# A change to a kernel

A Trainium2 kernel in Tile. Each change is traced through the code before it is run; then its result is given, and at the end why.

## The inputs

From the reference program:

~~~python
D_MODEL = 1024
BATCH = 1
SEQ = 256
DEPTH = 2
MIX_WIDTH = D_MODEL
SGU_CHUNK = 128
SGU_WIDTH = MIX_WIDTH // 2
SGU_GROUPS = 4
SGU_GROUP_DIM = SGU_WIDTH // SGU_GROUPS
ATT_WIDTH = MIX_WIDTH - SGU_WIDTH
ATT_HEAD_DIM = 64
ATT_HEADS = ATT_WIDTH // ATT_HEAD_DIM
IDX_HEADS = 4
IDX_HEAD_DIM = 64
TOPK_MAX = 256
ROPE_THETA = 500000.0
ROPE_FRACTION = 4
D_FF = 2816
Q_BLOCK = 128
RMS_EPS = 1e-6
N_MOD = 9
OFF_SGU_U = 0
OFF_SGU_V = OFF_SGU_U + SGU_WIDTH
OFF_Q = OFF_SGU_V + SGU_WIDTH
OFF_K = OFF_Q + ATT_WIDTH
OFF_V = OFF_K + ATT_WIDTH
OFF_IQ = OFF_V + ATT_WIDTH
OFF_IK = OFF_IQ + IDX_HEADS * IDX_HEAD_DIM
OFF_IW = OFF_IK + IDX_HEAD_DIM
PROJ_WIDTH = OFF_IW + IDX_HEADS
kernel_name = "hymba_gmlp_dsa_macaron_adaln"
_drawn_inputs = setup_inputs
def setup_inputs(seed: int = 0) -> dict:
    key = jax.random.key(seed)
    ks = jax.random.split(key, 24)
    f32 = jnp.float32
    L, D = DEPTH, D_MODEL
    def nrm(k, shape, scale):
        return jax.random.normal(k, shape, f32) * scale
    x = jax.random.normal(ks[0], (BATCH, SEQ, D), f32)
    c = jax.random.normal(ks[1], (BATCH, D), f32)
    positions = (jnp.arange(SEQ, dtype=jnp.int32)[None, :]
                 + jax.random.randint(ks[2], (BATCH, 1), 0, 4096, dtype=jnp.int32))
    return {
        "x": x,
        "c": c,
        "positions": positions,
        "ada_w": nrm(ks[3], (L, D, N_MOD * D), 0.5 * D ** -0.5),
        "ada_b": nrm(ks[4], (L, N_MOD * D), 0.01),
        "norm_ffn1": 1.0 + nrm(ks[5], (L, D), 0.02),
        "ffn1_w_in": nrm(ks[6], (L, D, 2 * D_FF), D ** -0.5),
        "ffn1_w_out": nrm(ks[7], (L, D_FF, D), D_FF ** -0.5),
        "norm_mix": 1.0 + nrm(ks[8], (L, D), 0.02),
        "mix_w_in": nrm(ks[9], (L, D, PROJ_WIDTH), D ** -0.5),
        "sgu_w": nrm(ks[10], (L, SGU_GROUPS, SGU_CHUNK, SGU_CHUNK), SGU_CHUNK ** -0.5),
        "sgu_b": 1.0 + nrm(ks[11], (L, SGU_GROUPS, SGU_CHUNK), 0.02),
        "mix_w_out": nrm(ks[12], (L, MIX_WIDTH, D), MIX_WIDTH ** -0.5),
        "norm_ffn2": 1.0 + nrm(ks[13], (L, D), 0.02),
        "ffn2_w_in": nrm(ks[14], (L, D, 2 * D_FF), D ** -0.5),
        "ffn2_w_out": nrm(ks[15], (L, D_FF, D), D_FF ** -0.5),
        "final_norm": 1.0 + nrm(ks[16], (D,), 0.02),
    }
def setup_inputs(seed=0):
    import zlib
    import numpy as np
    out = dict(_drawn_inputs(seed))
    spreads = {}
    factors = {'ada_b': 3.614,
     'norm_ffn1': 8.0,
     'norm_mix': 5.031,
     'sgu_b': 8.0,
     'norm_ffn2': 8.0,
     'final_norm': 2.866}
    for name, (base, spread) in spreads.items():
        noise = np.random.default_rng([zlib.crc32(name.encode()), seed]).standard_normal(out[name].shape)
        drawn = base * np.exp(spread * noise) if base else spread * noise
        out[name] = __import__('jax').numpy.asarray(drawn.astype(out[name].dtype))
    for name, factor in factors.items():
        out[name] = (out[name] * factor).astype(out[name].dtype)
    return out
~~~

## The kernel

This version passes the check below.

~~~python
import math
from contextlib import ExitStack
import concourse.bass as bass
import concourse.tile as tile
from concourse import mybir
from concourse.masks import make_identity
from concourse._compat import with_exitstack
F32 = mybir.dt.float32
F32R = mybir.dt.float32r
I32 = mybir.dt.int32
AF = mybir.ActivationFunctionType
ALU = mybir.AluOpType
AX = mybir.AxisListType
P = 128
D = 1024
KD = D // P
DFF = 2816
KF = DFF // P
DEPTH = 2
EPS = 1e-6
NB = 11
LEADJ = 8
LAG = 6
NRAW = 8
HOLD = 3
TAIL = 3
VX = 188
ADA_D = 8
D_EVP = 0
D_V = 0
D_V2 = 0
D_K = 0
D_Q = 0
D_SC = 12
EV_D = 1
TR_D = 3
MA0 = 8
MA1 = 30
NG = 4
GW = D // NG
SJ = D // (2 * GW)
AMIX = 0
PEJ = 4
RED_ACT = 1
SCOL = 3
SPUMP = 0
FA0 = 20
FA1 = 66
NSRAW = 8
NV = 2
GAP = 0
VA1 = 5
VA2 = 1
VA3 = 4
VB1 = 5
VB2 = 0
F0 = 14
F1 = 62
ADA0_ACT = 1
COL_D = 2
YH = 2
TRL = 5
XPOS = 0
WLEAD = 0
U_IT = 7
U_KT = 10
U_QT = 14
U_S = 16
U_PT = 21
U_PV = 25
U_SG = 18
U_SO = 22
U_TA = 23
U_EA = 23
U_V = 23
U_SC = 20
U_PE = 23
U_VA = 16
TKS = 2
U_KE = 9
U_QE = 12
PQ = 1
SQ_D = 1
NEG = -3.0e38
TAKEN = -3.2e38
BIG = 1.0e30
INV_FREQ = [1.0, 0.1939227432012558, 0.03760603070259094, 0.007292664609849453,
            0.0014142135623842478, 0.00027424818836152554, 5.3182957344688475e-05,
            1.0313385246263351e-05]
C1, C2, C3 = 6.28125, 0.0019350051879882812, 3.019916050561733e-07
PI_IN = 3.1415925
@with_exitstack
def trunk(ctx, tc, x_in, c_in, pos_in, ada_w, ada_b, norm_ffn1, ffn1_w_in, ffn1_w_out,
          norm_mix, mix_w_in, sgu_w, sgu_b, mix_w_out, norm_ffn2, ffn2_w_in, ffn2_w_out,
          final_norm, out):
    nc = tc.nc
    V, S, G, T = nc.vector, nc.scalar, nc.gpsimd, nc.tensor
    ctx.enter_context(tc.manual_schedule())
    const = ctx.enter_context(tc.tile_pool(name="const", bufs=1))
    small = ctx.enter_context(tc.tile_pool(name="small", bufs=2))
    rawp = ctx.enter_context(tc.tile_pool(name="rawp", bufs=NRAW))
    hlp = ctx.enter_context(tc.tile_pool(name="hlp", bufs=NB))
    aap = ctx.enter_context(tc.tile_pool(name="aap", bufs=2))
    vecp = ctx.enter_context(tc.tile_pool(name="vecp", bufs=NV))
    bankp = ctx.enter_context(tc.tile_pool(name="bankp", bufs=1, space=bass.MemoryType.PSUM))
    banks = [bankp.tile([P, 512], F32, name=f"bank{i}") for i in range(8)]
    def take():
        return banks.pop(0)
    def give(*ts):
        banks.extend(ts)
    def bcast_row(ap_row, n):
        return bass.AP(tensor=ap_row.tensor, offset=ap_row.offset, ap=[[0, P], [1, n]])
    ident = const.tile([P, P], F32, name="ident")
    make_identity(nc, ident)
    c_raw = const.tile([P, KD], F32, name="c_raw")
    nc.sync.dma_start(c_raw, c_in.rearrange("o (p j) -> (o p) j", p=P))
    ccol = const.tile([P, KD], F32, name="ccol")
    S.activation(ccol, c_raw, AF.Silu)
    negm = const.tile([P, 2 * P], F32, name="negm")
    V.memset(negm, 1.0)
    ones = const.tile([P, P], F32R, name="ones")
    V.tensor_copy(ones, negm[:, :P])
    mhalf = const.tile([P, 16], F32, name="mhalf")[:, :1]
    G.memset(mhalf, -0.5)
    def causal_mask():
        G.memset(negm, 0.0)
        G.affine_select(out=negm, in_=negm, pattern=[[-1, 2 * P]], compare_op=ALU.is_ge, fill=NEG,
                        base=P, channel_multiplier=1)
    posi = const.tile([P, 2], I32, name="posi")
    sbT = const.tile([P, DEPTH, 4], F32, name="sbT")
    cosT = const.tile([P, 2, 16], F32, name="cosT")
    sinT = const.tile([P, 2, 16], F32, name="sinT")
    def load_small():
        for b in range(2):
            G.dma_start(posi[:, b:b + 1], pos_in[:, b * P:(b + 1) * P].rearrange("o p -> p o"))
        for l in range(DEPTH):
            G.dma_start(sbT[:, l, :], sgu_b[l].rearrange("g t -> t g"))
    def rope_tables():
        posf = small.tile([P, 2], F32, name="posf", tag="posf")
        V.tensor_copy(posf, posi)
        yield
        invt = small.tile([P, 8], F32, name="invt", tag="invt")
        for i, f in enumerate(INV_FREQ):
            V.memset(invt[:, i:i + 1], f)
            yield
        for b in range(2):
            V.tensor_scalar(ang[:, b, :], invt, posf[:, b:b + 1], None, op0=ALU.mult)
            yield
        nf = const.tile([P, 2, 8], F32, name="nf")
        ni = const.tile([P, 2, 8], I32, name="ni")
        t2 = const.tile([P, 2, 8], F32, name="t2")
        for m in (2048.0, 1.0):
            V.tensor_scalar(nf, ang, 1.0 / (2 * math.pi * m), None, op0=ALU.mult)
            yield
            V.tensor_copy(ni, nf)
            yield
            V.tensor_copy(nf, ni)
            yield
            for cc in (C1, C2, C3):
                V.scalar_tensor_tensor(ang, nf, -cc * m, ang, op0=ALU.mult, op1=ALU.add)
                yield
        V.tensor_scalar(nf, ang, math.pi, None, op0=ALU.is_gt)
        yield
        V.tensor_scalar(t2, ang, -math.pi, None, op0=ALU.is_lt)
        yield
        V.tensor_tensor(nf, nf, t2, op=ALU.subtract)
        yield
        for cc in (C1, C2, C3):
            V.scalar_tensor_tensor(ang, nf, -cc, ang, op0=ALU.mult, op1=ALU.add)
            yield
        V.tensor_scalar(ang, ang, PI_IN, -PI_IN, op0=ALU.min, op1=ALU.max)
        yield
        S.activation(sinT[:, :, 8:16], ang, AF.Sin)
        yield
        S.activation(sinT[:, :, 0:8], ang, AF.Sin, scale=-1.0)
        yield
        V.scalar_tensor_tensor(t2, ang, -1.0, ang, op0=ALU.mult, op1=ALU.max)
        yield
        V.tensor_scalar(t2, t2, -1.0, math.pi / 2, op0=ALU.mult, op1=ALU.add)
        yield
        S.activation(cosT[:, :, 0:8], t2, AF.Sin)
        yield
        S.activation(cosT[:, :, 8:16], t2, AF.Sin)
        yield
    x = [const.tile([P, D], F32, name=f"x{b}") for b in range(2)]
    xm = [const.tile([P, D], F32, name=f"xm{b}") for b in range(2)]
    cols = const.tile([P, DEPTH, 96], F32, name="cols")
    ab = const.tile([P, DEPTH, 3, 2, KD], F32, name="ab")
    accs = [None]
    hThi = const.tile([P, 2, KD, P], F32R, name="hThi")
    hTlo = const.tile([P, 2, KD, P], F32R, name="hTlo")
    ang = const.tile([P, 2, 8], F32, name="ang")
    hT = [(hThi[:, b], hTlo[:, b]) for b in range(2)]
    seq = []
    n_w = [0]
    def add_w(src, kt, cols):
        seq.append(dict(k="w", src=src, kt=kt, cols=cols))
        n_w[0] += 1
    def add_ada(l, v, kind, scale, gn):
        return [dict(k="a", l=l, v=v, j=j, kind=kind, scale=scale, gn=gn) for j in range(KD)]
    def ffn_units(w_in, w_out):
        u = []
        chunks = [(c, 512) for c in range(0, DFF - 511, 512)]
        chunks.append((len(chunks) * 512, DFF - len(chunks) * 512))
        for c0, w in chunks:
            kt = 1024 // w
            for k0 in range(0, KD, kt):
                for off in (c0, DFF + c0):
                    u.append(dict(k="w", kt=kt, cols=w,
                                  src=w_in[k0 * P:(k0 + kt) * P, off:off + w].rearrange(
                                      "(k p) c -> p k c", p=P)))
        for k in range(KF):
            u.append(dict(k="w", kt=1, cols=D, src=w_out[k * P:(k + 1) * P, :].rearrange(
                "(k p) c -> p k c", p=P)))
        return u, chunks
    MIX_CHUNKS = [("idx", 2560 - VX, 324 + VX), ("k", 1536, 512), ("q", 1024, 512), ("va", 512, 512),
                  ("u", 0, 512), ("v", 2048, 512 - VX)]
    def mix_units(w_in, w_out):
        u = []
        for _, c0, w in MIX_CHUNKS:
            for k0 in range(0, KD, 2):
                u.append(dict(k="w", kt=2, cols=w,
                              src=w_in[k0 * P:(k0 + 2) * P, c0:c0 + w].rearrange(
                                  "(k p) c -> p k c", p=P)))
        for k in range(KD):
            u.append(dict(k="w", kt=1, cols=D, src=w_out[k * P:(k + 1) * P, :].rearrange(
                "(k p) c -> p k c", p=P)))
        return u
    def weave(us, ads, lo, hi):
        res, n = [], len(ads)
        tot = max(n // KD * (KD + GAP), 1)
        pos = [lo + (hi - lo) * (i // KD * (KD + GAP) + i % KD + GAP // 2) // tot for i in range(n)]
        ai = 0
        for i, e in enumerate(us):
            while ai < n and pos[ai] <= i:
                res.append(ads[ai])
                ai += 1
            res.append(e)
        res += ads[ai:]
        return res
    def vecs(l, names):
        r = []
        for nm in names:
            kind, i = nm[0], int(nm[1])
            gn = (norm_ffn1, norm_mix, norm_ffn2)[i - 1]
            v = (i - 1) * 3 + {"B": 0, "A": 1, "G": 2}[kind]
            r += add_ada(l, v, kind, 1.0 if i == 2 else 0.5, gn[l])
        return r
    phases = []
    names = [(l, nm) for l in range(DEPTH) for nm in ("A1", "B1", "G1", "A2", "B2", "G2", "A3", "B3", "G3")][2:]
    cuts = [VA1, VA2, VA3, VB1, VB2, len(names)]
    for l in range(DEPTH):
        u1, chunks = ffn_units(ffn1_w_in[l], ffn1_w_out[l])
        u2 = mix_units(mix_w_in[l], mix_w_out[l])
        u3, _ = ffn_units(ffn2_w_in[l], ffn2_w_out[l])
        n_f = 2 * KD // (1024 // chunks[0][1]) + KF
        phases += [("f", l, 1, n_f), ("m", l, 2, len(u2)), ("f", l, 3, n_f)]
        vl = []
        for q in range(3):
            vl.append(sum((vecs(a, [nm]) for a, nm in names[:cuts[3 * l + q]]), []))
            names = names[cuts[3 * l + q]:]
        w1 = weave(u1, vl[0], FA0 if l == 0 else F0, FA1 if l == 0 else F1)
        if l == 0:
            w0 = []
            nu = 8 // NG
            for g in range(NG):
                w0 += [dict(k="s", g=g, j0=j0) for j0 in range(0, KD, SJ)]
                if WLEAD:
                    w0 += w1[0 if g == 0 else nu * (g + 1):min(8, nu * (g + 2))]
                else:
                    w0 += w1[nu * g:nu * g + nu]
            w1 = w0 + w1[8:]
        seq += w1
        seq += weave(u2, vl[1], MA0, MA1)
        seq += weave(u3, vl[2], F0, F1)
    hold = [0]
    W = []
    ring = []
    sp, dp = [0], [0]
    n_x = [0]
    n_s, n_sd, n_r, n_rd, startp = [0], [0], [0], [0], [None]
    vec = {}
    pend = []
    def defer(n, fn):
        pend.append([n, fn])
    def item_done():
        run = []
        for p_ in pend:
            p_[0] -= 1
        run = [p_ for p_ in pend if p_[0] <= 0]
        for p_ in run:
            pend.remove(p_)
        for p_ in run:
            p_[1]()
    def flush():
        while pend:
            pend.pop(0)[1]()
    def dma_fill():
        while dp[0] < len(seq):
            e = seq[dp[0]]
            if e["k"] == "s":
                if n_s[0] - n_sd[0] >= NSRAW:
                    break
                n_s[0] += 1
            else:
                if n_r[0] - n_rd[0] >= NRAW:
                    break
                n_r[0] += 1
            if e["k"] == "s":
                t = startp[0].tile([P, D], F32, name="sraw", tag="sraw")
            else:
                t = rawp.tile([P, D], F32, name="raw", tag="raw")
            e["raw"] = t
            if n_x[0] < 2 and n_s[0] == (3, 5)[n_x[0]] or e["k"] == "w" and n_x[0] < 2:
                b = n_x[0]
                nc.sync.dma_start(x[b], x_in[0, b * P:(b + 1) * P, :])
                n_x[0] += 1
            if e["k"] == "w":
                kt, cols = e["kt"], e["cols"]
                e["view"] = t[:, :kt * cols].rearrange("p (k c) -> p k c", k=kt)
                nc.sync.dma_start(e["view"], e["src"])
            elif e["k"] == "s":
                j0, c0 = e["j0"], e["g"] * GW
                for v in range(2):
                    nc.sync.dma_start(t.rearrange("p (j v c) -> p j v c", j=SJ, v=2)[:, :, v, :],
                                      ada_w[0].rearrange("(p j) c -> p j c", j=KD)[
                                          :, j0:j0 + SJ, v * D + c0:v * D + c0 + GW])
            else:
                l, v, j = e["l"], e["v"], e["j"]
                if j == KD - 1 and e["kind"] == "G":
                    e["vec"] = vecp.tile([P, D], F32, name="vec", tag="vec")
                    nc.sync.dma_start(e["vec"], bcast_row(ada_b[l, v * D:(v + 1) * D], D))
                nc.sync.dma_start(t, ada_w[l].rearrange("(p j) c -> p j c", j=KD)[
                    :, j, v * D:(v + 1) * D])
            dp[0] += 1
    def ada_finish(e, hi, lo, slot):
        def run():
            t = e["vec"]
            for h in range(2):
                sl = slice(h * 512, h * 512 + 512)
                ps = tp_tile()
                T.matmul(ps, ones, hi[:, sl], start=True, stop=False)
                T.matmul(ps, ones, lo[:, sl], start=False, stop=True)
                V.tensor_tensor(t[:, sl], ps, t[:, sl], op=ALU.add)
                give(ps)
            vec[(e["l"], e["kind"], e["v"] // 3 + 1)] = t
            ring[slot] = True
        return run
    have = set()
    def col_bias(l, i, kind, cs, k0):
        n = cs.shape[-1]
        v = (i - 1) * 3 + (kind == "A")
        bias = cols[:, l, v * KD + k0:v * KD + k0 + n]
        have.add((l, i, kind))
        if kind == "A":
            gn = cols[:, l, 72 + (i - 1) * KD + k0:72 + (i - 1) * KD + k0 + n]
            dst = ab[:, l, i - 1, 0, k0:k0 + n]
            V.scalar_tensor_tensor(dst, cs, 1.0, bias, op0=ALU.add, op1=ALU.add)
            V.tensor_tensor(dst, dst, gn, op=ALU.mult)
        else:
            V.tensor_tensor(ab[:, l, i - 1, 1, k0:k0 + n], cs, bias, op=ALU.add)
    def col_finish(e, acc):
        def run():
            cs = small.tile([P, KD], F32, name="cs", tag="cs")
            def half(h):
                ps = transposes(lambda i: acc[:, (h * 4 + i) * P:(h * 4 + i + 1) * P], 4)
                def red():
                    V.tensor_reduce(cs[:, h * 4:h * 4 + 4], ps.rearrange("p (k t) -> p k t", k=4),
                                    axis=AX.X, op=ALU.add)
                    if h == 1:
                        col_bias(e["l"], e["v"] // 3 + 1, e["kind"], cs, 0)
                evac_later(EV_D, red)
            half(0)
            defer(COL_D, lambda: half(1))
        return run
    def pump(quota=2, force=False):
        dma_fill()
        if hold[0] > 0 and not force:
            return
        while sp[0] < len(seq) and quota > 0:
            e = seq[sp[0]]
            if e["k"] == "s":
                if "done" not in e:
                    break
                sp[0] += 1
                continue
            need = e["k"] == "w" or (e["kind"] == "G" and e["j"] == KD - 1)
            r = len(ring)
            if e["k"] == "w" and not force and len(W) - wcur[0] >= lead[0]:
                break
            if need and r >= NB and not ring[r - NB]:
                assert not force, (r, ring[r - NB:], wcur, [q[0] for q in pend])
                break
            if e["k"] == "a":
                j = e["j"]
                if j == 0:
                    aacc = accs[0] = aap.tile([P, D], F32, name="aacc", tag="aacc")
                    if ADA0_ACT:
                        S.activation(aacc, e["raw"], AF.Copy, scale=ccol[:, 0:1])
                    else:
                        V.tensor_scalar(aacc, e["raw"], ccol[:, 0:1], None, op0=ALU.mult)
                else:
                    aacc = accs[0]
                    V.scalar_tensor_tensor(aacc, e["raw"], ccol[:, j:j + 1], aacc,
                                           op0=ALU.mult, op1=ALU.add)
                if j == KD - 1 and e["kind"] != "G":
                    defer(ADA_D, col_finish(e, aacc))
            if need:
                ring.append(False)
                hi = hlp.tile([P, D], F32R, name="whi", tag="whi")
                lo = hlp.tile([P, D], F32R, name="wlo", tag="wlo")
                if e["k"] == "w":
                    n = e["kt"] * e["cols"]
                    src = e["raw"][:, :n]
                    quota -= 1
                else:
                    n = D
                    src = aacc
                S.activation(hi[:, :n], src, AF.Copy)
                V.tensor_tensor(lo[:, :n], src, hi[:, :n].bitcast(F32), op=ALU.subtract)
                if e["k"] == "w":
                    e["hi"], e["lo"], e["slot"] = hi, lo, r
                    W.append(e)
                else:
                    defer(ADA_D, ada_finish(e, hi, lo, r))
            sp[0] += 1
            n_rd[0] += 1
            dma_fill()
    wcur = [0, 0]
    lead = [NB]
    def next_w(b):
        while wcur[b] >= len(W):
            pump(1, force=True)
        e = W[wcur[b]]
        wcur[b] += 1
        kt, cols = e["kt"], e["cols"]
        n = kt * cols
        return (e["hi"][:, :n].rearrange("p (k c) -> p k c", k=kt),
                e["lo"][:, :n].rearrange("p (k c) -> p k c", k=kt), e["slot"])
    def release(b, w):
        if b == 1:
            ring[w[2]] = True
    def split_T(ps, hi, lo):
        S.activation(hi, ps, AF.Copy)
        V.tensor_tensor(lo, ps, hi.bitcast(F32), op=ALU.subtract)
    def mm3(ps, ahi, alo, whi, wlo, first, last):
        T.matmul(ps, ahi, whi, start=first, stop=False)
        T.matmul(ps, ahi, wlo, start=False, stop=False)
        T.matmul(ps, alo, whi, start=False, stop=last)
    rstd = {}
    HALF = [slice(0, 512), slice(512, 1024)]
    PARTS = [slice(0, 512), slice(512, 768), slice(768, 1024)]
    ssq = {}
    def square(b, sl, first):
        if first:
            ssq[b] = [small.tile([P, 4], F32, name="ss", tag="ss"), 0]
        ss, c = ssq[b]
        S.activation(xm[b][:, sl], x[b][:, sl], AF.Square, accum_out=ss[:, c:c + 1])
        ssq[b][1] += 1
        if ssq[b][1] == 3:
            V.tensor_tensor(ss[:, 0:1], ss[:, 0:1], ss[:, 1:2], op=ALU.add)
    def finish_stats(b):
        ss, n = ssq[b]
        ms = small.tile([P, 1], F32, name="ms", tag="ms")
        V.tensor_scalar(ms, ss[:, 0:1], ss[:, n - 1:n], D * EPS, op0=ALU.add, op1=ALU.add)
        r = small.tile([P, 1], F32, name="rstd", tag="rstd")
        G.tensor_tensor(r, ms, mhalf, op=ALU.pow)
        rstd[b] = r
    def norm_scale(b, h):
        V.tensor_scalar(xm[b][:, HALF[h]], x[b][:, HALF[h]], rstd[b], D ** 0.5, op0=ALU.mult, op1=ALU.mult)
    def norm_T(b, l, i, h):
        assert (l, i, "A") in have and (l, i, "B") in have
        hi, lo = hT[b]
        ps = transposes(lambda q: xm[b][:, (h * 4 + q) * P:(h * 4 + q + 1) * P], 4)
        y = xm[b].rearrange("p (k t) -> p k t", k=KD)
        for q in range(4):
            k = h * 4 + q
            A, B = ab[:, l, i - 1, 0, k:k + 1], ab[:, l, i - 1, 1, k:k + 1]
            if h < YH:
                S.activation(y[:, k, :], ps[:, q * P:(q + 1) * P], AF.Identity, bias=B, scale=A)
            else:
                V.tensor_scalar(y[:, k, :], ps[:, q * P:(q + 1) * P], A, B, op0=ALU.mult, op1=ALU.add)
        give(ps)
        def split():
            sl = slice(h * 4, h * 4 + 4)
            S.activation(hi[:, sl, :], y[:, sl, :], AF.Copy)
            V.tensor_tensor(lo[:, sl, :], y[:, sl, :], hi[:, sl, :].bitcast(F32), op=ALU.subtract)
        return split
    def update(b, l, i, acc, sl):
        V.scalar_tensor_tensor(xm[b][:, sl], acc, 1.0 if i == 2 else 0.5, vec[(l, "G", i)][:, sl],
                               op0=ALU.mult, op1=ALU.mult)
        V.tensor_tensor(x[b][:, sl], x[b][:, sl], xm[b][:, sl], op=ALU.add)
    def final_scale(b, sl):
        V.scalar_tensor_tensor(x[b][:, sl], x[b][:, sl], D ** 0.5, fin_g[0][:, sl], op0=ALU.mult, op1=ALU.mult)
    def after_sub(b, pi):
        if pi + 1 < len(phases):
            _, l2, i2, _ = phases[pi + 1]
            finish_stats(b)
            hold[0] = HOLD
            def fin():
                for h in range(2):
                    norm_scale(b, h)
            def tr():
                for fn in [norm_T(b, l2, i2, h) for h in range(2)]:
                    fn()
            defer(1, fin)
            defer(TRL, tr)
        else:
            finish_stats(b)
            for sl in (HALF if b == 0 else PARTS)[1:]:
                final_scale(b, sl)
            V.tensor_scalar(x[b][:, HALF[0]], x[b][:, HALF[0]], rstd[b], None, op0=ALU.mult)
            nc.sync.dma_start(out[0, b * P:(b + 1) * P, HALF[0]], x[b][:, HALF[0]])
            S.activation(x[b][:, HALF[1]], x[b][:, HALF[1]], AF.Copy, scale=rstd[b])
            S.dma_start(out[0, b * P:(b + 1) * P, HALF[1]], x[b][:, HALF[1]])
    def project(b, pi, n, operand, hook):
        _, l, i, _ = phases[pi]
        final = pi + 1 == len(phases)
        parts = PARTS if final and b == 1 else HALF
        bk = [take() for _ in parts]
        acc = [t[:, :sl.stop - sl.start] for t, sl in zip(bk, parts)]
        def part(k, w, h):
            ahi, alo = operand(k)
            mm3(acc[h], ahi, alo, w[0][:, 0, parts[h]], w[1][:, 0, parts[h]], k == 0, k == n - 1)
        for k in range(n - TAIL):
            w = next_w(b)
            release(b, w)
            for h in range(len(parts)):
                part(k, w, h)
            hook(k)
            yield
        ws = [next_w(b) for _ in range(TAIL)]
        for h, sl in enumerate(parts):
            for i_ in range(TAIL):
                part(n - TAIL + i_, ws[i_], h)
                if h + 1 == len(parts):
                    release(b, ws[i_])
                if i_ == 1 and h == 0:
                    hook(n - TAIL)
                    yield
            if h < 2:
                hook(n - TAIL + h + 1)
            update(b, l, i, acc[h], sl)
            give(bk[h])
            if h == 0 and SQ_D and not final:
                defer(SQ_D, lambda b=b, sl=sl: square(b, sl, True))
            else:
                square(b, sl, h == 0)
            if final and h + 1 == len(parts):
                final_scale(b, parts[0])
            if h + 1 == len(parts):
                after_sub(b, pi)
            elif b == 1:
                hold[0] = 1 << 20
            if h != 1 or len(parts) == 2:
                yield
    def ffn_gen(b, pi, env):
        hi, lo = hT[b]
        f = 0
        for c0, w in chunks[:1]:
            kt = 1024 // w
            acc = [take() for _ in range(2)]
            for k0 in range(0, KD, kt):
                for s in range(2):
                    w_ = next_w(b)
                    wh, wl = w_[:2]
                    release(b, w_)
                    for kk in range(kt):
                        k = k0 + kk
                        mm3(acc[s][:, :w], hi[:, k, :], lo[:, k, :], wh[:, kk, :], wl[:, kk, :],
                            k == 0, k == KD - 1)
                    last = k0 + kt == KD and s == 1
                    if last:
                        def ev(acc=acc, f=f, w=w):
                            a = xm[b][:, 512:1024]
                            S.activation(a[:, :w], acc[0][:, :w], AF.Silu)
                            V.tensor_tensor(a[:, :w], a[:, :w], acc[1][:, :w], op=ALU.mult)
                            give(*acc)
                            def tr(n=w // P):
                                aThi, aTlo = env["aThi"], env["aTlo"]
                                ps = transposes(lambda i: a[:, i * P:(i + 1) * P], n)
                                def ev2():
                                    split_T(ps[:, :n * P].rearrange("p (k t) -> p k t", k=n),
                                            aThi[:, f:f + n, b, :], aTlo[:, f:f + n, b, :])
                                evac_later(EV_D, ev2)
                            defer(TR_D, tr)
                        defer(EV_D, ev)
                    yield
            f += w // P
        aThi, aTlo = env["aThi"], env["aTlo"]
        yield from project(b, pi, KF, lambda k: (aThi[:, k, b, :], aTlo[:, k, b, :]), lambda k: None)
    def joint_gen(env):
        aThi, aTlo = env["aThi"], env["aTlo"]
        f = chunks[0][1] // P
        for c0, w in chunks[1:]:
            kt, nj = 1024 // w, w // P
            acc = [take() for _ in range(nj)]
            for k0 in range(0, KD, kt):
                for s in range(2):
                    w_ = next_w(0)
                    wcur[1] = wcur[0]
                    wh, wl = w_[:2]
                    release(1, w_)
                    last = k0 + kt == KD and s == 1
                    for j in range(nj):
                        o = acc[j][:, s * 256:(s + 1) * 256]
                        sl = slice(j * P, (j + 1) * P)
                        for kk in range(kt):
                            k = k0 + kk
                            ahi, alo = hThi[:, :, k, :], hTlo[:, :, k, :]
                            first = k == 0 and s == 0
                            T.matmul(o, wh[:, kk, sl], ahi, start=first, stop=False,
                                     skip_group_check=True)
                            T.matmul(o, wh[:, kk, sl], alo, start=False, stop=False,
                                     skip_group_check=True)
                            T.matmul(o, wl[:, kk, sl], ahi, start=False, stop=k == KD - 1,
                                     skip_group_check=True)
                    if last:
                        for j in range(nj):
                            a = xm[0][:, j * 256:(j + 1) * 256]
                            S.activation(a, acc[j][:, :256], AF.Silu)
                            V.tensor_tensor(a, a, acc[j][:, 256:], op=ALU.mult)
                            give(acc[j])
                            if j % 2:
                                a2 = xm[0][:, (j - 1) * 256:(j + 1) * 256].rearrange(
                                    "p (f b t) -> p f b t", f=2, b=2)
                                split_T(a2, aThi[:, f + j - 1:f + j + 1], aTlo[:, f + j - 1:f + j + 1])
                    yield
            f += nj
    def rope(t, nh, b, pool):
        v = t.rearrange("p (h d) -> p h d", d=64)
        xr = v[:, :, 0:16]
        t1 = pool.tile([P, 8, 16], F32, name="rt", tag="rt", bufs=1)
        V.tensor_tensor(t1[:, :nh, 0:8], v[:, :, 8:16],
                        sinT[:, b:b + 1, 0:8].to_broadcast([P, nh, 8]), op=ALU.mult)
        V.tensor_tensor(t1[:, :nh, 8:16], v[:, :, 0:8],
                        sinT[:, b:b + 1, 8:16].to_broadcast([P, nh, 8]), op=ALU.mult)
        V.tensor_tensor(xr, xr, cosT[:, b:b + 1, :].to_broadcast([P, nh, 16]), op=ALU.mult)
        V.tensor_tensor(xr, xr, t1[:, :nh], op=ALU.add)
    tp_n = [0]
    tp_ev = {}
    tp_bank = {}
    def tp_tile():
        m = tp_n[0]
        tp_n[0] += 1
        if m - 2 in tp_ev:
            tp_ev.pop(m - 2)()
        t = tp_bank[m] = take()
        return t
    def evac_later(n, fn, tiles=1):
        done = []
        mine = range(tp_n[0] - tiles, tp_n[0])
        def run():
            if not done:
                done.append(1)
                fn()
                give(*[tp_bank.pop(m) for m in mine])
        for m in mine:
            tp_ev[m] = run
        if n is not None:
            defer(n, run)
        return run
    def transposes(src, n):
        ps = tp_tile()
        for i in range(n):
            T.transpose(ps[:, i * P:(i + 1) * P], src(i), ident)
        return ps
    def sgu_prep(l, env):
        wr = xm[1][:, :512].rearrange("p (g s) -> p g s", g=4)
        G.dma_start(wr, sgu_w[l].rearrange("g t s -> t g s"))
        G.affine_select(out=wr, in_=wr, pattern=[[0, 4], [-1, P]], compare_op=ALU.is_ge, fill=0.0,
                        base=0, channel_multiplier=1)
        wT = const.tile([P, 4, P], F32, name="sguT", tag="sguT")
        def fin():
            ps = transposes(lambda i: wr[:, i, :], 4)
            S.activation(wT.rearrange("p g t -> p (g t)"), ps, AF.Copy)
            give(ps)
        env["sgu_fin"] = fin
        env["sgu_T"] = wT
    def copy(dve, out, src):
        if dve:
            V.tensor_copy(out, src)
        else:
            S.activation(out, src, AF.Copy)
    def mix_gen(b, pi, env):
        _, l, _, _ = phases[pi]
        hi, lo = hT[b]
        pool = env["pool"]
        wT = sguT[l]
        nk = (b + 1) * P
        ns = b + 1
        kiT, kT, vS = env["kiT"], env["kT"], env["v"]
        hooks = {}
        def at(u, fn):
            hooks.setdefault(u, []).append(fn)
        st = {}
        def evac_idx():
            acc = st["acc_idx"]
            t = pool.tile([P, 512], F32, name="idx", tag="row", bufs=4)
            S.activation(t[:, 0:320], acc[:, VX:VX + 320], AF.Copy)
            S.activation(t[:, 384:388], acc[:, VX + 320:VX + 324], AF.Copy)
            copy(D_V2, vS[:, b, 512 - VX:512], acc[:, 0:VX])
            give(acc)
            rope(t[:, 0:320], 5, b, pool)
            S.activation(t[:, 320:384], t[:, 256:320], AF.Copy)
            st["idx"] = t
        def tr_idx():
            t = st["idx"]
            st["tp_idx"] = transposes(lambda i: t[:, i * P:(i + 1) * P], 3)
        def ev_idx():
            ps = st["tp_idx"]
            qiT = pool.tile([P, 2, P], F32, name="qiT", tag="qiT", bufs=1)
            S.activation(qiT.rearrange("p a t -> p (a t)"), ps[:, 0:2 * P], AF.Copy)
            S.activation(kiT[:, b * P:(b + 1) * P], ps[:, 2 * P:3 * P], AF.Copy)
            st["qiT"] = qiT
        def logits():
            qiT = st["qiT"]
            st["lg"] = []
            for e in range(2):
                bk = take()
                ps = bk.rearrange("p (i t) -> p i t", i=2)
                st.setdefault("lgb", []).append(bk)
                o = 64 * e
                for i in range(2):
                    T.matmul(ps[:, i, :nk], qiT[o:o + 64, i, :], kiT[o:o + 64, :nk],
                             start=True, stop=True)
                st["lg"].append(ps)
        def relu():
            rl = pool.tile([P, 4, 2 * P], F32, name="rl", tag="big")
            for e in range(2):
                S.activation(rl[:, e::2, :nk], st["lg"][e][:, :, :nk], AF.Relu)
                give(st["lgb"][e])
            st["rl"] = rl
        def score():
            rl, t = st["rl"], st["idx"]
            sc = pool.tile([P, 2 * P], F32, name="score", tag="score")
            st["sc"] = sc[:, :nk]
            prev = negm[:, 2 * P - nk:]
            for h in range(4):
                V.scalar_tensor_tensor(sc[:, :nk], rl[:, h, :nk], t[:, 384 + h:385 + h], prev,
                                       op0=ALU.mult, op1=ALU.add)
                prev = sc[:, :nk]
        def topk(r0, r1):
            sc = st["sc"]
            for r in range(r0, r1):
                m8 = small.tile([P, 8], F32, name="m8", tag="m8")
                V.max(out=m8, in_=sc)
                V.match_replace(out=sc, in_to_replace=m8, in_values=sc, imm_value=TAKEN)
        def mask():
            sc = st["sc"]
            V.scalar_tensor_tensor(sc, sc, TAKEN, negm[:, 2 * P - nk:], op0=ALU.not_equal,
                                   op1=ALU.is_gt)
        def evac_qk(nm):
            t = pool.tile([P, 512], F32, name="row", tag="row", bufs=4)
            if nm == "q":
                S.activation(t, st["acc_q"], AF.Copy, scale=0.125)
            else:
                S.activation(t, st["acc_k"], AF.Copy)
            give(st["acc_" + nm])
            rope(t, 8, b, pool)
            st[nm] = t
        def tr_qk(nm):
            t = st[nm]
            st["tp_" + nm] = transposes(lambda i: t[:, i * P:(i + 1) * P], 4)
        def ev_k():
            copy(D_K, kT[:, :, b * P:(b + 1) * P], st["tp_k"].rearrange("p (a t) -> p a t", a=4))
        def ev_q():
            qT = pool.tile([P, 4, P], F32, name="qT", tag="qT", bufs=1)
            copy(D_Q, qT.rearrange("p a t -> p (a t)"), st["tp_q"])
            st["qT"] = qT
            st["nmx"] = small.tile([P, 8], F32, name="nmx", tag="nmx")
            st["sum"] = small.tile([P, 8], F32, name="sum", tag="sum")
        def s_mm(g):
            qT = st["qT"]
            st["S_ps", g] = []
            for e in range(2):
                bk = take()
                ps = bk.rearrange("p (i t) -> p i t", i=2)
                st.setdefault(("sb", g), []).append(bk)
                o = 64 * e
                for i in range(2):
                    T.matmul(ps[:, i, :nk], qT[o:o + 64, g * 2 + i, :], kT[o:o + 64, g * 2 + i, :nk],
                             start=True, stop=True)
                st["S_ps", g].append(ps)
        def s_ev(g):
            sS = pool.tile([P, 4, 2 * P], F32, name="sS", tag="big")
            st["S", g] = sS
            for e in range(2):
                V.scalar_tensor_tensor(sS[:, e::2, :nk],
                                       st["sc"][:, None, :].to_broadcast([P, 2, nk]), -BIG,
                                       st["S_ps", g][e][:, :, :nk], op0=ALU.mult, op1=ALU.add)
                give(st["sb", g][e])
            V.tensor_reduce(st["nmx"][:, g * 4:g * 4 + 4], sS[:, :, :nk], axis=AX.X, op=ALU.max,
                            negate=True)
        def soft(g):
            sS, nmx, sm = st["S", g], st["nmx"], st["sum"]
            for hh in range(4):
                h = g * 4 + hh
                S.activation(sS[:, hh, :nk], sS[:, hh, :nk], AF.Exp, bias=nmx[:, h:h + 1],
                             accum_out=sm[:, h:h + 1])
        def recip(g):
            sm = st["sum"]
            V.reciprocal(sm[:, g * 4:g * 4 + 4], sm[:, g * 4:g * 4 + 4])
        def scale_p(g):
            sS, sm = st["S", g], st["sum"]
            for hh in range(4):
                h = g * 4 + hh
                if not D_SC >> (2 * b + g) & 1:
                    S.activation(sS[:, hh, :nk], sS[:, hh, :nk], AF.Copy, scale=sm[:, h:h + 1])
                else:
                    V.tensor_scalar(sS[:, hh, :nk], sS[:, hh, :nk], sm[:, h:h + 1], None, op0=ALU.mult)
        def tr_p(g):
            sS = st["S", g]
            st["tp_P", g] = [transposes(lambda i: sS[:, i, s * P:(s + 1) * P], 4) for s in range(ns)]
        def ev_p(g):
            pt = pool.tile([P, 4, 2, P], F32, name="PT", tag="PT")
            st["PT", g] = pt
            for s in range(ns):
                copy(D_EVP >> (2 * b + g) & 1, pt[:, :, s, :],
                     st["tp_P", g][s].rearrange("p (a t) -> p a t", a=4))
        def evac_v():
            copy(D_V, vS[:, b, :512 - VX], st["acc_v"][:, :512 - VX])
            give(st["acc_v"])
        def pv(g):
            pt = st["PT", g]
            if g == 0:
                st["pv"] = take()
            ps = st["pv"]
            for hh in range(4):
                h = g * 4 + hh
                o = 64 * (h % 2)
                for s in range(ns):
                    T.matmul(ps[o:o + 64, (h // 2) * P:(h // 2 + 1) * P],
                             vS[:, s, h * 64:(h + 1) * 64], pt[:, hh, s, :],
                             start=s == 0, stop=s == ns - 1)
        def evac_att():
            nhi, nlo = st["aout"]
            split_T(st["pv"].rearrange("p (k t) -> p k t", k=4), nhi[:, 4:8, :], nlo[:, 4:8, :])
            give(st["pv"])
        def evac_gelu(nm):
            t = pool.tile([P, 512], F32, name=nm, tag="row", bufs=4)
            S.activation(t, st["acc_" + nm], AF.Gelu)
            give(st["acc_" + nm])
            st[nm] = t
        def sgu_mm():
            va = st["va"]
            ps = take()
            for g in range(4):
                T.matmul(ps[:, g * P:(g + 1) * P], wT[:, g, :], va[:, g * P:(g + 1) * P],
                         start=True, stop=True)
            st["mixed"] = ps
        def sgu_out():
            ps, u = st["mixed"], st["u"]
            for g in range(4):
                sl = slice(g * P, (g + 1) * P)
                V.scalar_tensor_tensor(u[:, sl], ps[:, sl], sbT[:, l, g:g + 1], u[:, sl],
                                       op0=ALU.add, op1=ALU.mult)
            give(ps)
        def tr_a():
            u = st["u"]
            st["tp_a"] = transposes(lambda i: u[:, i * P:(i + 1) * P], 4)
        def ev_a():
            nhi, nlo = hT[b]
            split_T(st["tp_a"].rearrange("p (k t) -> p k t", k=4), nhi[:, 0:4, :], nlo[:, 0:4, :])
            st["aout"] = (nhi, nlo)
        def at_tr(u, tr, ue, ev, tiles=1):
            run = []
            def tr_():
                tr()
                run.append(evac_later(None, ev, tiles))
            at(u, tr_)
            at(ue, lambda: run[0]())
        at(4, evac_idx)
        at_tr(U_IT, tr_idx, U_IT + 1, ev_idx)
        at(U_IT + 2, logits)
        at(U_IT + 3, relu)
        at(U_IT + 4, score)
        for r in range(4):
            at(U_IT + 5 + r * TKS // 2, lambda r=r: topk(2 * r, 2 * r + 2))
        at(U_IT + 5 + 2 * TKS, mask)
        at(U_KE, lambda: evac_qk("k"))
        at_tr(U_KT, lambda: tr_qk("k"), U_KT + 1, ev_k)
        at(U_QE, lambda: evac_qk("q"))
        at_tr(U_QT, lambda: tr_qk("q"), U_QT + 1, ev_q)
        for g in range(2):
            at(U_S + g, lambda g=g: s_mm(g))
            at(U_S + 1 + g, lambda g=g: s_ev(g))
            at(U_S + 2 + g, lambda g=g: soft(g))
            at(U_SC - 1 + g, lambda g=g: recip(g))
            at(U_SC + g, lambda g=g: scale_p(g))
            at_tr(U_PT + g, lambda g=g: tr_p(g), U_PE + g, lambda g=g: ev_p(g), ns)
            at(U_PV, lambda g=g: pv(g))
        at(U_PV + 1, evac_att)
        at(U_VA, lambda: evac_gelu("va"))
        at(U_SG, sgu_mm)
        at(20, lambda: evac_gelu("u"))
        at(U_SO, sgu_out)
        at_tr(U_TA, tr_a, U_EA, ev_a)
        at(U_V, evac_v)
        u_i = 0
        for nm, c0, w in MIX_CHUNKS:
            acc = take()
            for k0 in range(0, KD, 2):
                w_ = next_w(b)
                wh, wl = w_[:2]
                release(b, w_)
                for kk in range(2):
                    k = k0 + kk
                    mm3(acc[:, :w], hi[:, k, :], lo[:, k, :], wh[:, kk, :], wl[:, kk, :],
                        k == 0, k == KD - 1)
                st["acc_" + nm] = acc
                for fn in hooks.get(u_i, ()):
                    fn()
                u_i += 1
                yield
        def operand(j):
            ahi, alo = st["aout"]
            return ahi[:, j, :], alo[:, j, :]
        def hook(j):
            for fn in hooks.get(u_i + j, ()):
                fn()
        yield from project(b, pi, KD, operand, hook)
    sguT = {}
    cbc = {}
    su = {}
    def start_views(g):
        su[g] = []
        for _ in range(KD // SJ):
            while seq[spos[0]]["k"] != "s":
                spos[0] += 1
            e = seq[spos[0]]
            spos[0] += 1
            e["done"] = True
            su[g] += [e["raw"][:, q * 2 * GW:(q + 1) * 2 * GW] for q in range(SJ)]
    def start_pe(g):
        for j in range(PEJ):
            T.matmul(su["dps"][g % 2], su["diag"][:, j, :], su[g][j], start=j == 0, stop=j == PEJ - 1)
    def start_acc(g, n=0):
        acc = su["acc"][:, g % 2 * 512:g % 2 * 512 + 512]
        prev = su["dps"][g % 2]
        for j in range(PEJ, KD):
            V.scalar_tensor_tensor(acc, su[g][j], ccol[:, j:j + 1], prev, op0=ALU.mult, op1=ALU.add)
            prev = acc
            if KD - 1 - j < n:
                pump(1, force=True)
        n_sd[0] += KD // SJ
        if g + 2 >= NG:
            give(su["dps"][g % 2])
    def start_col(g):
        ps = su["cps"] = tp_tile()
        for c in range(4):
            o = g % 2 * 512 + (c + 2) % 4 * P
            T.transpose(ps[:, c * P:(c + 1) * P], su["acc"][:, o:o + P], ident)
    def start_red(g):
        ps = su["cps"]
        cs = small.tile([P, KD], F32, name="cs", tag="cs")
        if RED_ACT:
            for c in range(4):
                S.activation(su["tmp"][:, 0, 0], ps[:, c * P:(c + 1) * P], AF.Copy, accum_out=cs[:, c:c + 1])
        else:
            V.tensor_reduce(cs[:, 0:4], ps.rearrange("p (k t) -> p k t", k=4), axis=AX.X, op=ALU.add)
        give(ps)
        col_bias(0, 1, "A", cs[:, 0:2], 2 * g)
        col_bias(0, 1, "B", cs[:, 2:4], 2 * g)
    def start_hT(g, b):
        xh = su["xhT"]
        for k in (2 * g, 2 * g + 1):
            A, B = ab[:, 0, 0, 0, k:k + 1], ab[:, 0, 0, 1, k:k + 1]
            S.activation(hT[b][0][:, k, :], xh[:, k, b, :], AF.Identity, bias=B, scale=A)
            V.tensor_scalar(su["tmp"][:, k - 2 * g, b, :], xh[:, k, b, :], A, B, op0=ALU.mult, op1=ALU.add)
        V.tensor_tensor(hT[b][1][:, 2 * g:2 * g + 2, :], su["tmp"][:, :, b, :],
                        hT[b][0][:, 2 * g:2 * g + 2, :].bitcast(F32), op=ALU.subtract)
    def start_x(b):
        for h in range(2):
            norm_scale(b, h)
            ps = transposes(lambda q: xm[b][:, (h * 4 + q) * P:(h * 4 + q + 1) * P], 4)
            S.activation(su["xhT"][:, h * 4:h * 4 + 4, b, :], ps.rearrange("p (k t) -> p k t", k=4), AF.Copy)
            give(ps)
    def load_cols(l):
        if l == 0:
            su["rows"] = startp[0].tile([P, DEPTH, P], F32, name="rows", tag="rows", bufs=1)
        r = su["rows"][:96, l, :]
        G.dma_start(r[:72, :], ada_b[l].rearrange("(r c) -> r c", c=P))
        for i, w in enumerate((norm_ffn1, norm_mix, norm_ffn2)):
            G.dma_start(r[72 + i * KD:72 + (i + 1) * KD, :], w[l].rearrange("(r c) -> r c", c=P))
    def col_T(l):
        ps = tp_tile()
        T.transpose(ps[:, :96], su["rows"][:96, l, :], ident[:96, :96])
        S.activation(cols[:, l, :], ps[:, :96], AF.Copy)
        give(ps)
    rope_it = rope_tables()
    fin_g = [None]
    spos = [0]
    def start(item):
        n = 8 // NG
        load_cols(0)
        su["xhT"] = startp[0].tile([P, KD, 2, P], F32, name="xhT", tag="xhT", bufs=1)
        su["tmp"] = startp[0].tile([P, 2, 2, P], F32, name="stmp", tag="stmp", bufs=1)
        su["diag"] = startp[0].tile([P, PEJ, P], F32, name="diag", tag="diag", bufs=1)
        su["acc"] = aap.tile([P, D], F32, name="aacc", tag="aacc")
        su["dps"] = [take() for _ in range(2)]
        dma_fill()
        for j in range(PEJ):
            S.activation(su["diag"][:, j, :], ident, AF.Copy, scale=ccol[:, j:j + 1])
        hold[0] = 1 << 20
        start_views(0)
        start_pe(0)
        def stats(b):
            for h in range(2):
                square(b, HALF[h], h == 0)
            finish_stats(b)
        stats(0)
        start_x(0)
        start_acc(0)
        if XPOS == 0:
            stats(1)
            start_x(1)
        col_T(0)
        load_cols(1)
        load_small()
        start_col(0)
        for g in range(NG):
            last = g + 1 == NG
            if g == 0 or not AMIX:
                pump(n, force=True)
            if not last:
                start_views(g + 1)
                start_pe(g + 1)
            start_red(g)
            start_hT(g, 0)
            if g == 0 and XPOS == 2:
                stats(1)
                start_x(1)
            start_hT(g, 1)
            if not last:
                start_acc(g + 1, n if AMIX else 0)
            else:
                hold[0] = 0
                pump(SPUMP)
            for q in range(2 * n):
                if q == SCOL and not last:
                    start_col(g + 1)
                item(q // n)
            if SCOL == 2 * n and not last:
                start_col(g + 1)
        col_T(1)
        hold[0] = 0
        causal_mask()
    gens = {}
    for pi, (kind, l, i, n) in enumerate(phases):
        with ExitStack() as es:
            env = {}
            cnt = [0, 0]
            gens = {}
            def item(b):
                if b not in gens:
                    gens[b] = (ffn_gen if kind == "f" else mix_gen)(b, pi, env)
                next(gens[b])
                cnt[b] += 1
                item_done()
                hold[0] -= 1
                if pi == 0 and cnt[0] > 10:
                    next(rope_it, None)
                pump(PQ)
            if pi == 0:
                with tc.tile_pool(name="startp", bufs=NSRAW) as sp_:
                    startp[0] = sp_
                    start(item)
            env["pool"] = es.enter_context(tc.tile_pool(name=f"ph{pi}", bufs=2))
            one = es.enter_context(tc.tile_pool(name=f"po{pi}", bufs=1))
            if kind == "f":
                env["aThi"] = one.tile([P, KF, 2, P], F32R, name="aThi")
                env["aTlo"] = one.tile([P, KF, 2, P], F32R, name="aTlo")
            else:
                env["kiT"] = one.tile([P, 2 * P], F32, name="kiT")
                env["kT"] = one.tile([P, 4, 2 * P], F32, name="kT")
                env["v"] = one.tile([P, 2, 512], F32, name="vS")
            def both(stop):
                while cnt[1] < stop:
                    if cnt[0] < stop and cnt[0] - cnt[1] <= LAG:
                        item(0)
                        if pi == len(phases) - 1 and cnt[0] == n - 10:
                            fin_g[0] = vecp.tile([P, D], F32, name="vec", tag="vec")
                            nc.sync.dma_start(fin_g[0], bcast_row(final_norm, D))
                    else:
                        item(1)
            if kind == "f":
                both(n - KF)
                lead[0] = LEADJ
                for q, _ in enumerate(joint_gen(env)):
                    item_done()
                    hold[0] -= 1
                    if pi == 0:
                        next(rope_it, None)
                        next(rope_it, None)
                    pump(2)
                    if i == 1 and q == 4:
                        sgu_prep(l, env)
                        sguT[l] = env["sgu_T"]
                        defer(6, env["sgu_fin"])
                lead[0] = NB
            both(n)
_INS = ['x', 'c', 'positions', 'ada_w', 'ada_b', 'norm_ffn1', 'ffn1_w_in', 'ffn1_w_out',
        'norm_mix', 'mix_w_in', 'sgu_w', 'sgu_b', 'mix_w_out', 'norm_ffn2', 'ffn2_w_in',
        'ffn2_w_out', 'final_norm']
_OUTS = [((1, 256, 1024), 'float32')]
def kernel(**inputs):
    import numpy as _np
    import concourse.bacc as _bacc
    import concourse.tile as _tile
    from concourse import mybir as _mybir
    from concourse.bass_utils import run_bass_kernel_spmd as _run
    nc = _bacc.Bacc("TRN2", target_bir_lowering=False, num_devices=1,
                     dynamic_dma_scratch_size=4096)
    arrays, args = {}, []
    for name in _INS:
        a = _np.ascontiguousarray(inputs[name])
        arrays[f"in_{name}_dram"] = a
        args.append(nc.dram_tensor(f"in_{name}_dram", a.shape, _mybir.dt.from_np(a.dtype),
                                   kind="ExternalInput").ap())
    for i, (shape, dtype) in enumerate(_OUTS):
        dt = _mybir.dt.from_np(_np.dtype(dtype))
        args.append(nc.dram_tensor(f"out_{i}_dram", shape, dt, kind="ExternalOutput").ap())
    with _tile.TileContext(nc) as tc:
        trunk(tc, *args)
    r = _run(nc, [arrays], core_ids=[0])
    return r.results[0]["out_0_dram"]
~~~

## The check

Each version is built for the chip and then run in the instruction-level simulator with its race detector on. The run must end, and the outputs must be finite and agree with the reference within bounds. A version can fail by a data race, a semaphore race, a deadlock, NaN or inf, wrong values, a read of memory that it has not written, or a refusal by the build. The simulator fills memory that was never written with NaN and refuses most reads of bytes that still belong to an earlier tile. Tile gives a tile its slot at its first write; tiles of one tag take their slots in the order in which the code first writes them, while other ready work may be reordered; a deadlock over slots is found when the kernel is built.

## Change 1, to the kernel above

~~~diff
--- before.py
+++ after.py
@@ -20,10 +20,10 @@
 EPS = 1e-6
 NB = 11
 LEADJ = 8
-LAG = 6
+LAG = 7
 NRAW = 8
 HOLD = 3
-TAIL = 3
+TAIL = 2
 VX = 188
 ADA_D = 8
 D_EVP = 0
@@ -54,11 +54,11 @@
 VA3 = 4
 VB1 = 5
 VB2 = 0
-F0 = 14
-F1 = 62
+F0 = 22
+F1 = 64
 ADA0_ACT = 1
 COL_D = 2
-YH = 2
+YH = 1
 TRL = 5
 XPOS = 0
 WLEAD = 0
@@ -535,11 +535,8 @@
                 part(n - TAIL + i_, ws[i_], h)
                 if h + 1 == len(parts):
                     release(b, ws[i_])
-                if i_ == 1 and h == 0:
-                    hook(n - TAIL)
-                    yield
             if h < 2:
-                hook(n - TAIL + h + 1)
+                hook(n - TAIL + h)
             update(b, l, i, acc[h], sl)
             give(bk[h])
             if h == 0 and SQ_D and not final:
~~~

### Trace

1. The diff, hunk by hunk.
   - `LAG` 6→7: how far block 0 runs ahead of block 1 in `both`. It touches the interleaving of all pool tags, banks and the weight ring.
   - `TAIL` 3→2: weights pulled together at the end of `project`.
   - `F0`, `F1` 14,62→22,64: where ada loads are woven into `u3` (both layers) and into `u1` of layer 1. It touches `vec`, `aacc` and ring slots.
   - `YH` 2→1: half 1 of `norm_T` goes to Vector.
   - `project`: the middle `yield` and `hook(n - TAIL)` go, and the later hook becomes `hook(n - TAIL + h)`.

2. Item counts. For an FFN, `n_f = 8 + 22 = 30`. `project` yielded 19+1+1+1 = 22 times and now yields 20+1+1 = 22. With three parts the h=1 yield is skipped, giving 20+1+1 = 22. Mix is 24+6+2 = 32. Hooks in mix cover j=0..5, then 6 and 7. The last registered hook is `U_PV + 1` = 26, so j=2, before operand 4 is used at k=4. The generators match `both(n)`.

3. `update` for h=0 still falls in project item 20. The deferred first `square` runs at the `item_done` of that item, before item 21 calls `square(b, sl, False)`. Statistics keep their order.

4. YH. `V.tensor_scalar(y[:, k, :], ps[...], A, B, ...)` has one PSUM tensor, two fp32 [P,1] scalars and an SBUF output. The Trainium skill's PSUM page permits one PSUM tensor input on VectorE. `split` still follows it. Closed.

5. Ring of NB=11. Can a forced pump hit the assertion? A block-0 item runs with difference at most 7, so the new slot is 7 past the oldest unreleased. At the tail two weights are pulled, giving 8; formerly 6+2 = 8. One G slot in the window gives 9, and up to 10 is allowed. A G slot is released after 8 items, during which block 0 pulls at most 9 weights. No assertion.

6. Weave. In the last phase only G3 remains, 8 entries. Its j=7 sits at 22+42·7/8 = 58, so project k=14. Even if it is pumped there, 8 alternating items end by k=17, and the `update` reading `vec[(1,"G",3)]` is at item 20. In layer 0 phase 3, B1' ends at 22+42·23/32 = 52 of 66, with deferrals of 8+2+1 items, before `norm_T`. In layer 1 phase 1, B2' ends at 37. `vec` holds at most two live tiles (G3 and G1', G1' and G2', G3' and final). Closed.

7. Banks in mix. `both` first runs block-0 items 0..7. After that block 1's item c directly follows block 0's item c+7, and block 0's item c+8 comes next. The densest moment is block 1's item 9: accumulators k and q plus two logits banks make 4, while block 0 after item 16 holds the u accumulator and two score banks, 3. Total 7 of 8, with no transpose bank outstanding (ev_q ran at 15, ev_idx at 8). Block 0 item 16 peaks at 4, with block 1 at 2 after item 8. Enough.

8. Pool tags in mix. `row` has 4 slots. A block holds idx over 4..11, k over 9..10, q over 12..14, va over 16..18 and u over 20..23; with the other block seven or eight items away, at most about three are live. `qT`, `qiT` and `PT` are read out before the other block reaches them.

9. Tag `big` in pool `ph{pi}`, bufs=2. Its tiles are `rl` and `sS`.
   - `rl` is written by `relu` at U_IT+3 = 10 and last read by `score` at 11.
   - `sS` of g=0 is written at U_S+1 = 17 and last read by `tr_p(0)` at 21.
   - `sS` of g=1 is written at 18 and last read by `tr_p(1)` at 22.

   With LAG 6, block 1's item c followed block 0's item c+6. The order was b0:16, b1:10 (rl), b0:17 (sS0), b1:11 (score reads rl), b0:18 (sS1). The sS1 write found rl's slot free.

10. With LAG 7 the order is b0:17 (`sS0` written), b1:10 (block 1's `rl` written into the slot of block 0's finished rl), b0:18 (`s_ev(1)` first writes `sS1`), b1:11 (`score`). At b0:18 both slots are live: one holds `sS0`, whose last read is b0:21, and the other holds block 1's `rl`, whose last read is `score` at b1:11. `sS1` is a third live tile in two slots.

11. Can either slot free first? `s_ev(1)` begins with `V.scalar_tensor_tensor(sS...)` on Vector. The reader that frees `rl` is `V.scalar_tensor_tensor(sc..., rl[...])`, also Vector and later in code. The other reader, `tr_p(0)`, is on Tensor at item 21, later again, behind `scale_p(0)` at item 20 (Scalar). The Trainium skill's tensor engine page says Vector's queue is strict FIFO, so in code order the Vector write waits on a Vector read standing behind it.

12. Could reordering rescue it? `score` of block 1 needs only its `rl`, its `idx` row, `negm` and the second `score` slot, none of which depends on `s_ev(1)`. A scheduler free to hoist it would escape. The kernel, however, enters `tc.manual_schedule()`, and its own bookkeeping (`ring`, `n_rd`, banks by hand) supposes code order per engine. The printed lines do not define how that mode treats a blocked head, which leaves a residual chance.

13. Weighing. Counts, hooks, ring, banks, weave and YH all close. The one fault is the `big` tag in the first mix phase: three live tiles over two slots, with the releasing reads behind the waiting write. It precedes any numeric effect, and a build-time slot deadlock is the expected first failure.

Verdict before the run: it deadlocks (chance of passing: 14 in 100).

### Result

The version deadlocked.

~~~text
DeadlockException: Deadlock detected!
Tile sS_2845 (needed by I-2846, InstTensorScalarPtr from kernel.py::786) is waiting for a slot of tag 'big' of pool 'ph1' (bufs=2); all of that tag's slots are held by rl_2822, sS_2805.
Tile raw_2869 (needed by I-2870, InstDMACopy from kernel.py::321) is waiting for a slot of tag 'raw' (without tag= or offset=, a tile's tag is its name) of pool 'rawp' (bufs=8); all of that tag's slots are held by raw_2672, raw_2696, raw_2727, raw_2746, raw_2761, raw_2797, raw_2814, raw_2833.
If the tiles on a line above must be live at the same time, raise bufs= for their tag or give some of them another tag.
  line 1121, in kernel: with _tile.TileContext(nc) as tc:
~~~

## Trying a fix

Step 10 found this fault: sS_2845, first written by I-2846, is its third live tile, while rl_2822 and sS_2805 hold both slots of big in ph1. raw_2869 likely queues behind that. A third slot is the missing piece; both users of the tag must request it, and LAG stays 7.

~~~diff
--- before.py
+++ after.py
@@ -724,5 +724,5 @@
                 st["lg"].append(ps)
         def relu():
-            rl = pool.tile([P, 4, 2 * P], F32, name="rl", tag="big")
+            rl = pool.tile([P, 4, 2 * P], F32, name="rl", tag="big", bufs=3)
             for e in range(2):
                 S.activation(rl[:, e::2, :nk], st["lg"][e][:, :, :nk], AF.Relu)
@@ -781,5 +781,5 @@
                 st["S_ps", g].append(ps)
         def s_ev(g):
-            sS = pool.tile([P, 4, 2 * P], F32, name="sS", tag="big")
+            sS = pool.tile([P, 4, 2 * P], F32, name="sS", tag="big", bufs=3)
             st["S", g] = sS
             for e in range(2):
~~~

At b0:18 the two score tiles and block 1's rl now each have a slot, and later big tiles come after their slots are read out. The cost is 4 KiB per partition: mix pools grow from about 38.5 to 42.5 KiB, below the 44 KiB of aThi and aTlo in an FFN phase. The row, score, PT and vec tags close on recount. A later aacc or ring wait that this deadlock hid is the remaining risk, judged small. Chance of passing: 89 in 100.

The patched version passed the check.

The pass confirms that a third slot in `big` removes the deadlock with every hunk of change 1 kept; the patched version was not run on a chip. It cures the fault for the check and adds no order. It gives up 4 KiB per partition in mix phases. That "both users of the tag must request it" was not tested by setting one line alone. A tag of its own for `rl`, or a smaller lag in mix phases, is another place to mend.

## Why change 1 failed

The deciding rule is that a tag has as many slots as its `bufs`, and that its tiles are first written in code order; the pool line and the section on the check give it. Where `tc.manual_schedule()` keeps each engine in code order, as here, a first write cannot wait on a read that stands behind it on the same engine. Before the change, `LAG = 6` put block 1's `score` ahead of block 0's `s_ev(1)`, so the slot's last read already stood earlier.

On a chip. The build stops while the instructions are being ordered, so no program exists and nothing reaches a chip.

The trace in hindsight. Steps 9 and 10 decided it and hold: items 17, 10, 18 and 11 recount as written. Step 11 gave the right releasing reads. Step 12 left open whether `tc.manual_schedule()` would hoist `score`; the result settles that it did not escape. The error is raised at the `with _tile.TileContext(nc) as tc:` line, as the context closes after `trunk` has returned. The Python bookkeeping of steps 2 and 5 to 7 (generator counts, the ring assertion, `banks.pop(0)`, the `have` assertion and the `vec` lookups) had therefore already run to the end in the failing version. The slot claims for other tags beyond the stop, such as the two `vec` tiles of step 6, were first exercised by the patched version, whose pass bears them out along with the item order, the weave and the `YH` change. No second fault appeared. The trace did not foresee the wait on `raw`; it was likely downstream, and it is gone in the patched version.

To carry over. When a change alters how far one block's generator runs ahead of another sharing a pool, write out the interleaved items for each tag and check that, at each first write, some slot is still unused or its last read already stands earlier in code. A last read that stands later can still free the slot, but only if neither it nor anything kept ahead of it on its engine has to wait for that write.
